# A change to a kernel

A Trainium2 kernel in raw Bass. Each change is traced through the code before it is run; then its result is given, and at the end why.

## The inputs

From the reference program:

~~~python
D_MODEL = 1024
BATCH = 1
SEQ = 128
DEPTH = 2
DEC_BATCH = 1
DEC_SEQ = 256
PAST_LEN = 128
GRID_W = 64
N_MIXERS = 2
N_SSD_LAYERS = (DEPTH + 1) // 2
N_GDN_LAYERS = DEPTH // 2
SSD_D_INNER = 2 * D_MODEL
SSD_HEADDIM = 64
SSD_HEADS = SSD_D_INNER // SSD_HEADDIM
SSD_GROUPS = 8
SSD_STATE = 128
SSD_CONV = 3
SSD_CHUNK = 128
SSD_XBC = SSD_D_INNER + 2 * SSD_GROUPS * SSD_STATE
SSD_IN = SSD_D_INNER + SSD_XBC + 2 * SSD_HEADS
GDN_K_HEADS = 8
GDN_V_HEADS = 16
GDN_HEAD_K = 128
GDN_HEAD_V = 128
GDN_QK = GDN_K_HEADS * GDN_HEAD_K
GDN_V = GDN_V_HEADS * GDN_HEAD_V
GDN_QKV = 2 * GDN_QK + GDN_V
GDN_CONV = 3
GDN_CHUNK = 64
GDN_IN = GDN_QKV + GDN_V + 4 * GDN_V_HEADS
D_FF = 2816
FFN_CONV = 3
DEEPNORM_ALPHA = (2.0 * DEPTH) ** 0.25
DEEPNORM_BETA = (8.0 * DEPTH) ** -0.25
LN_EPS = 1e-5
RMS_EPS = 1e-6
kernel_name = 'bidir_ssd_gdn_prefix_dit_step'
~~~

The reference program's inputs, by name, type and shape:

~~~text
x_prompt: float32 [1, 128, 1024]
x_sample: float32 [1, 256, 1024]
state_ssd_fwd: float32 [1, 1, 32, 64, 128]
state_ssd_bwd: float32 [1, 1, 32, 64, 128]
state_gdn_fwd: float32 [1, 1, 16, 128, 128]
state_gdn_bwd: float32 [1, 1, 16, 128, 128]
c: float32 [1, 1024]
c_ctx: float32 [1024]
w_ada: float32 [2, 1024, 6144]
b_ada: float32 [2, 6144]
ln_g: float32 [2, 2, 1024]
ln_b: float32 [2, 2, 1024]
ssd_w_in: float32 [1, 1024, 6208]
ssd_conv_w: float32 [1, 3, 4096]
ssd_conv_b: float32 [1, 4096]
ssd_dt_bias: float32 [1, 2, 32]
ssd_a_log: float32 [1, 2, 32]
ssd_d: float32 [1, 32]
ssd_norm_w: float32 [1, 2048]
ssd_w_out: float32 [1, 2048, 1024]
gdn_w_in: float32 [1, 1024, 6208]
gdn_conv_w: float32 [1, 3, 4096]
gdn_dt_bias: float32 [1, 2, 16]
gdn_a_log: float32 [1, 2, 16]
gdn_norm_w: float32 [1, 128]
gdn_w_out: float32 [1, 2048, 1024]
ffn_w_up: float32 [2, 1024, 5632]
ffn_conv_w: float32 [2, 3, 3, 2816]
ffn_conv_b: float32 [2, 2816]
ffn_w_down: float32 [2, 2816, 1024]
~~~

## The kernel

This version passes the check below. Parts that the changes do not touch are left out, as marked.

~~~python
from contextlib import ExitStack
import concourse.bass as bass
from concourse import mybir
F32 = mybir.dt.float32
F32R = mybir.dt.float32r
BF16 = mybir.dt.bfloat16
ALU = mybir.AluOpType
ACT = mybir.ActivationFunctionType
AX_X = mybir.AxisListType.X
P = 128
DEPTH = 2
D = 1024
DT = D // P
TOK = 384
NCH = TOK // P
CTX, LAT1, LAT2 = range(NCH)
GRID_W = 64
GRID_H = 256 // GRID_W
N_IN = 49
CONV_T = 32
# ... lines 21 to 31 left out
SSD_H, SSD_P, SSD_G = 32, 64, 8
GDN_H, GDN_KH = 16, 8
TRI = 32
RAW = 4
ADA_1 = 2 * DT
ADA_2 = 6 * DT
ADA_3 = 2 * ADA_T - ADA_1 - ADA_2
SPL = 2
VEC = {}
# ... lines 41 to 48 left out
MASKS = ("ident", "le", "ge", "gt", "lt", "ones")
class Idx:
# ... lines 51 to 59 left out
    def mod(self, m):
        assert self.i is None or self.step % m == 0
        return self.base % m
    def div(self, m):
        assert self.i is None or self.step % m == 0
        return Idx(self.base // m, self.i, self.step // m)
# ... lines 66 to 77 left out
        self.raw0, self.own0 = raw0, own0
def trunk(nc, io):
    ctx = ExitStack()
    with ctx:
        def sem(name):
            return ctx.enter_context(nc.semaphore(name))
# ... lines 84 to 96 left out
        masks = put("masks", [P, len(MASKS), P], F32)
# ... lines 98 to 116 left out
        proj0 = nc.sbuf_usable_end // 32 * 32 - nbytes([P, 48, TOK], F32)
        rows_at = proj0 - nbytes([P, P + 3], F32)
        arow = put("arow", [P, P], F32, at=rows_at)
        pick = put("pick", [P, P + 3], F32, at=rows_at)
        proj = put("proj", [P, 48, TOK], F32, at=proj0)
        conv_out = proj[:, 0:CONV_T, :]
        gate = proj[:, CONV_T:48, :]
# ... lines 124 to 130 left out
        def mask(name):
            return masks[:, MASKS.index(name), :]
        def v(name):
            a, b = VEC[name]
            return vec[:, a:b]
        eps = v("eps")
        ident, ones = mask("ident"), mask("ones")
        cond = v("cond").rearrange("p (k c) -> p k c", c=2)
        ps = ctx.enter_context(nc.psum_tensor("ps", [P, 8, 512], F32))
# ... lines 140 to 153 left out
        phase = {p.name: p for p in order}
        consts_in, masks_in, x_in = sem("consts_in"), sem("masks_in"), sem("x_in")
        raw_in = [sem(f"raw_in{s}") for s in range(RAW)]
        ada_used = sem("ada_used")
        hi_ready = sem("hi_ready")
        lo_ready = sem("lo_ready")
        blk_done = sem("blk_done")
        cond_zero, cond_silu = sem("cond_zero"), sem("cond_silu")
        ada_row, ada_tr = sem("ada_row"), sem("ada_tr")
        ada_ready = sem("ada_ready")
# ... lines 164 to 167 left out
        conv_silu = sem("conv_silu")
        gate_done = sem("gate_done")
        gated = sem("gated")
        resid = sem("resid")
# ... lines 172 to 174 left out
        f_silu = sem("f_silu")
# ... lines 176 to 180 left out
        dt_abs, dt_exp, dt_one, dt_ln, dt_rows, dt_tr, dt_tok, dt_cum, dt_dec, dt_last, dt_ch = (
# ... lines 182 to 188 left out
        def load_block(sp, p, j):
            b = j + p.raw0
            if j.i is not None or j.base >= RAW:
                sp.wait_ge(ada_used if p.kind == "ada" else lo_ready, (j + (p.own0 - RAW + 1)).val)
            elif b.base >= RAW:
                s, count = used(b.base - RAW)
                sp.wait_ge(s, count + 1)
            sp.dma_start(raw[:, b.mod(RAW), 0:p.kt * P], p.src[j.val]).then_inc(raw_in[b.mod(RAW)], 16)
# ... lines 197 to 199 left out
        def load_first(sp, p):
            for k in range(RAW):
                load_block(sp, p, Idx(k))
# ... lines 203 to 219 left out
        def in_runs(eng, lo, hi, one, runs):
            for a, b, more in runs:
# ... lines 222 to 224 left out
                def both(j, more=more):
                    one(j)
                    more(j)
                steps(eng, max(a, lo), min(b, hi), both)
                lo = min(b, hi)
            steps(eng, lo, hi, one)
        def multiply(pe, p, lo, hi, q, rhi, rlo, free, free0, banks, ready=None, runs=()):
# ... lines 232 to 254 left out
        def tile_done(eng, p, t, q=1):
            eng.wait_ge(blk_done, ((t + 1) * q + (p.own0 + SPL)).val)
        def staggered(eng, p, split, runs):
            for lo, hi, evacuate in runs:
                ahead = min(hi, p.n - 2)
                def both(s):
                    split(s + 2)
                    evacuate(s)
# ... lines 263 to 267 left out
        def ada_block(pe, b, bank, k, n):
            pe.wait_ge(raw_in[b.mod(RAW)], ((b.div(RAW) + 1) * 16).val)
            for t in range(DT):
                q = 32 * (t % 4)
                mm = pe.matmul(ps[q:q + 32, bank, 0:P], scond[:, t, ZW - 2 * k:ZW - 2 * k + 32],
                               raw[:, b.mod(RAW), t * P:(t + 1) * P], tile_position=(0, q),
                               start=(k == 0 and t < 4), stop=(k == n - 1 and t >= DT - 4))
            mm.then_inc(ada_used, 1)
        def ada_columns(pe, n, bank):
            pe.matmul(ps[:, bank, 0:2 * n], arow[:, :], v("fold")[:, 0:2 * n], start=True, stop=True).then_inc(ada_tr, 1)
        def ada_bias(dve, bank, first, n):
            return dve.tensor_tensor(ada_flat[:, bass.ds(first, n), :],
                                     ps[:, bank, 0:2 * n].rearrange("p (n c) -> p n c", c=2),
                                     v("b_ada")[:, bass.ds(first, n)].unsqueeze(2).to_broadcast([P, n, 2]), ALU.add)
# ... lines 282 to 290 left out
        def ada_rows(act, bank, n):
            act.activation(arow[:, :], ps[:, bank, 0:P], ACT.Copy).then_inc(ada_row, 1)
# ... lines 293 to 366 left out
        l_sq, l_mm, l_std, l_inv, l_bc, l_done = (sem(x) for x in ("l_sq", "l_mm", "l_std", "l_inv", "l_bc", "l_done"))
# ... lines 368 to 397 left out
        def in_act(act, lay):
# ... lines 399 to 420 left out
            else:
                def squared(f):
                    def both(t):
                        f(t)
                        l2_square(act, t + (-L2_SQUARE))
# ... lines 426 to 485 left out
        def back_dve(dve, n):
            def add(t):
# ... lines 488 to 519 left out
        def up_dve(dve, lay):
# ... lines 521 to 547 left out
            def product(j):
                t = j.div(2)
                dve.wait_ge(f_silu, (t + (FF_T * lay + 3)).val)
# ... lines 551 to 564 left out
        rows = put("rows", [P, 8, TOK], F32, at=hhi_at)
        NH = (SSD_H, GDN_H)
        NB = tuple(6 * n for n in NH)
        tok_s = small[:, 0:2 * NCH * 64].rearrange("p (k c n) -> p k c n", k=2, c=NCH)
        tok_g = small[:, 0:NCH * 64].rearrange("p (c n) -> p c n", c=NCH)
        dec_s = small[:, 384:384 + NCH * NB[0]].rearrange("p (c n) -> p c n", c=NCH)
        dec_g = small[:, 384:384 + NCH * NB[1]].rearrange("p (c n) -> p c n", c=NCH)
        wdt = small[:, 960:1152].rearrange("p (c n) -> p c n", c=NCH)
        DT_CH = 9
        def decay_act(act, lay):
# ... lines 575 to 577 left out
            act.activation(rows[32:64, 6, :], rows[32:64, 0, :], ACT.Exp, scale=-1.0).then_inc(dt_exp, 1)
            act.wait_ge(dt_one, lay + 1)
            act.activation(rows[0:64, 4, :], rows[0:64, 3, :], ACT.Ln).then_inc(dt_ln, 1)
# ... lines 581 to 584 left out
            i.then_inc(dt_dec, 1)
        def decay_dve(dve, lay):
# ... lines 587 to 592 left out
            tile_done(dve, phase[("ssd_in", "gdn_in")[lay]], Idx(48))
# ... lines 594 to 596 left out
            dve.tensor_scalar(r[3], r[2], 1.0, None, ALU.add).then_inc(dt_one, 1)
# ... lines 598 to 609 left out
            else:
                dve.tensor_scalar(rows[0:32, 1, :], rows[0:32, 7, :], ea[0:32, :], -1.0, ALU.mult, ALU.mult)
                dve.tensor_scalar(rows[32:64, 2, :], rows[32:64, 6, :], 1.0, None, ALU.add).then_inc(dt_one, 1)
                dve.wait_ge(dt_one, lay + 2)
                dve.reciprocal(rows[32:64, 1, :], rows[32:64, 2, :]).then_inc(dt_rows, 1)
            dve.wait_ge(dt_tr, lay + 1)
            w = (2 if lay == 0 else 1) * NCH * 64
            dve.tensor_copy(small[:, 0:w], ps[:, 1, 0:w]).then_inc(dt_tok, 1)
            dve.wait_ge(dt_dec, lay + 1)
            if lay == 0:
                dve.tensor_tensor(wdt, dec_s[:, :, 64:128], tok_s[:, 0], ALU.mult).then_inc(dt_last, 1)
        def decay_pe(pe, lay):
            pe.wait_ge(dt_rows, lay + 1)
            for k in range(2 if lay == 0 else 1):
                for c in range(NCH):
                    r = rows[0:64, (7, 1)[k] if lay == 0 else 1, c * P:(c + 1) * P]
                    mm = pe.transpose(ps[:, 1, (k * NCH + c) * 64:(k * NCH + c + 1) * 64], r, ident[0:64, 0:64])
# ... lines 627 to 629 left out
            for c in range(NCH):
                a = tok_s[:, 1, c, :] if lay == 0 else tok_g[:, c, 0:32]
                o = ps[:, 6 + c // 2, (c % 2) * NB[lay]:(c % 2 + 1) * NB[lay]]
                for k, (m, lo, hi) in enumerate((("le", 0, h), ("ge", h, 2 * h), ("gt", 0, h), ("lt", h, 2 * h))):
                    pe.matmul(o[:, k * h:(k + 1) * h], mask(m), a[:, lo:hi], start=True, stop=True)
                mm = pe.matmul(o[:, 4 * h:6 * h], ones, a[:, 0:2 * h], start=True, stop=True)
            mm.then_inc(dt_cum, 1)
        st = [scratch0]
# ... lines 638 to 912 stand in the diff
        def rms_act(act):
            std = small[:, 0:TOK]
            def square(t):
                act.wait_ge(rms_mm, (t + 1).val)
                act.activation(evac[:, t.mod(2) + 6, :], gate[:, t.val, :], ACT.Square).then_inc(rms_sq, 1)
# ... lines 918 to 920 left out
        def rms_pe(pe):
            pe.sem_inc(rms_mm, 2)
# ... lines 923 to 925 left out
        def mixer_hi(act, lay):
            def one(t):
                if lay == 0:
                    act.wait_ge(y_scaled, (t + 1).val)
                act.activation(yhi[:, t.val, :], gate[:, t.val, :], ACT.Copy).then_inc(y_hi, 1)
# ... lines 931 to 953 left out
        st[0] = scratch0
# ... lines 955 to 981 left out
        ge = put("ge", [P, 2, 512], F32, at=L_at)
# ... lines 983 to 990 left out
        (tri_in, tri_ready, g_zero, g_kkq, g_kqs, g_r, g_seg, g_e, g_et, g_kkb, g_n, g_qk, g_dg, g_pad, g_vt, g_vtok, g_kt,
         g_ktok, g_wk, g_kd, g_chain, g_ud, g_td, g_dgd, g_dga, g_w5, g_n5d, g_n5a, g_o5, g_o5d, g_o5a, g_w6, g_n6d,
         g_n6a, g_o6, g_fd, g_fa, g_tr, g_vna, g_vnd, g_wt, g_wta, g_wtd, g_s0, g_st, g_so, g_sout, g_sd, g_s1, g_qs,
         g_qm, g_om, g_tot, g_sq, g_sum, g_ss, g_rs, g_on, g_yt, g_v) = (sem(x) for x in (
# ... lines 995 to 1005 left out
        def col(t, c, first, d, i):
# ... lines 1007 to 1015 left out
        def gdn_sp(sp):
            p = phase["ada_late"]
            load_first(sp, p)
            sp.wait_ge(dt_dec, 2)
            for i in range(HG):
                if i:
                    sp.wait_ge(g_om, 3 * i)
                sp.dma_start(S0[:, :, :], io["s_gdn"][i]).then_inc(g_s0, 16)
# ... lines 1024 to 1028 left out
        def gdn_pe(pe):
# ... lines 1030 to 1042 left out
            def segments(i, c):
                bank = SEG_BANK[c]
                if i:
                    pe.wait_ge(g_tot, 3 * i - (1 if c == 0 else 0))
                pe.wait_ge(g_r, 3 * i + c + 1)
                pe.matmul(ps[:, bank, :], mask("le"), gr[:, c % 2, 0, :], start=True, stop=False)
                pe.matmul(ps[:, bank, :], mask("ge"), gr[:, c % 2, 1, :], start=False, stop=True).then_inc(g_seg, 1)
# ... lines 1050 to 1054 left out
            def token_rows(i):
                if i:
                    pe.wait_ge(g_v, 3 * i)
                for c in range(NCH):
                    if c == LAT2:
                        pe.wait_ge(g_kqs, 3 * i + 2)
                    for h in range(4):
                        mm = pe.transpose(ps[:, (1, 5, 2)[c], h * P:(h + 1) * P], proj[:, 16 + 4 * i + h, tokens(c)], ident)
                    mm.then_inc(g_vt, 1)
                for c in range(NCH):
                    pe.wait_ge(g_qk, 3 * i + (2, 2, 1)[c])
                    for k in range(2):
                        n = (c % 2) * 256 + k * P
                        mm = pe.transpose(ps[:, (3, 3, 4)[c], n:n + P], proj[:, 8 + 2 * i + k, tokens(c)], ident)
                    mm.then_inc(g_kt, 1)
            def conditioning(i):
                p = phase["ada_late"]
                pe.wait_ge(g_qk, 3 * i + 3)
                for n in range(ADA_L):
                    ada_block(pe, Idx(p.raw0 + ADA_L * i + n), 0, n, ADA_L)
                pe.wait_ge(ada_row, 1 + SSD_G + i + 1)
                ada_columns(pe, ADA_L, 0)
# ... lines 1077 to 1165 left out
            def outputs(i, c):
                pe.wait_ge(g_qm, 3 * i + c + 1)
                for h in range(4):
                    for d in range(2):
                        mm = pe.matmul(ps[:, (4, 4, 5)[c], h * P:(h + 1) * P], qkm[:, c % 2, d, h * P:(h + 1) * P],
                                       vn[:, TASKS.index((c, d)), h * P:(h + 1) * P], start=(d == 0), stop=(d == 1))
                mm.then_inc(g_om, 1)
            def back(i, c):
                pe.wait_ge(g_on, 3 * i + c + 1)
                if c == CTX:
                    pe.wait_ge(g_s1, 2 * i + 2)
                else:
                    pe.wait_ge(g_v, 3 * i + c)
                for h in range(4):
                    mm = pe.transpose(ps[:, 1, h * P:(h + 1) * P], ot[:, 2, h * P:(h + 1) * P], ident)
                mm.then_inc(g_yt, 1)
# ... lines 1182 to 1232 left out
        def gdn_act(act):
# ... lines 1234 to 1242 left out
            def decays(i, c):
                act.wait_ge(g_seg, 3 * i + c + 1)
                if c == LAT2:
                    act.wait_ge(g_n, 3 * i + 1)
                act.activation(ge[:, c % 2, :], ps[:, SEG_BANK[c], :], ACT.Exp).then_inc(g_e, 1)
# ... lines 1248 to 1317 left out
        def gdn_pool(pool):
            pool.wait_ge(dt_dec, 2)
            def decay_rows(i, c):
                if c == LAT2:
                    pool.wait_ge(g_seg, 3 * i + 1)
                elif i:
                    pool.wait_ge(g_st, 4 * i)
                for d, m in enumerate(("gt", "lt")):
                    a = pool.tensor_tensor(h4(gr[:, c % 2, d, :]), mask(m).unsqueeze(1).to_broadcast([P, 4, P]),
                                           heads4(col(tok_g, c, 0, d, i)), ALU.mult)
                a.then_inc(g_r, 1)
# ... lines 1329 to 1347 left out
            for i in range(HG):
# ... lines 1349 to 1367 left out
                def masked(c):
                    if c == CTX:
                        pool.wait_ge(g_wt, 4 * i + 4)
                    if c == LAT2:
                        pool.wait_ge(g_om, 3 * i + 1)
                    for d, m in enumerate(("le", "ge")):
                        a = pool.tensor_tensor(h4(qkm[:, c % 2, d, :]), h4(qkc[:, c, :]),
                                               mask(m).unsqueeze(1).to_broadcast([P, 4, P]), ALU.mult)
                    a.then_inc(g_qm, 1)
# ... lines 1377 to 1388 left out
        def gdn_dve(dve):
# ... lines 1390 to 1424 left out
            def invert_128(i):
# ... lines 1426 to 1449 left out
                lo, hi = slice(0, 64), slice(64, 128)
# ... lines 1451 to 1467 left out
            def total(i, c):
# ... lines 1469 to 1481 left out
                dve.tensor_reduce(ss[:, c, 0, :], h4(t), AX_X, ALU.add).then_inc(g_sum, 1)
                dve.wait_ge(g_sum, 3 * i + c + 1)
                dve.tensor_scalar(ss[:, c, 1, :], ss[:, c, 0, :], 1.0 / P, RMS_EPS, ALU.mult, ALU.add).then_inc(g_ss, 1)
            def normed(i, c):
# ... lines 1486 to 1488 left out
                dve.tensor_tensor(h4(ot[:, 2, :]), h4(ot[:, 0, :]), heads4(ss[:, c, 2, :]), ALU.mult).then_inc(g_on, 1)
            def gated_out(i, c):
                dve.wait_ge(g_yt, 3 * i + c + 1)
                z = gate[:, 4 * i:4 * i + 4, tokens(c)]
                dve.scalar_tensor_tensor(z, h4(ps[:, 1, :]), nw[:, 0:1], z, ALU.mult, ALU.mult).then_inc(g_v, 1)
            dve.wait_ge(g_zero, 1)
            for i in range(HG):
# ... lines 1496 to 1506 left out
                for d in range(2):
                    dve.wait_ge(g_st, 4 * i + 3 + d)
                    dve.wait_ge(g_sd, 2 * i + d + 1)
                    dve.tensor_tensor(S1[:, d, :], S1[:, d, :], ps[:, d, :], ALU.add).then_inc(g_s1, 1)
# ... lines 1511 to 1518 left out
                normed(i, LAT2)
            gated_out(HG - 1, LAT2)
            dve.wait_ge(ada_ready, ADA_MID + HG)
            ada_scale(dve, 1, 4).then_inc(ada_ready, 1)
        block = ctx.enter_context(nc.Block())
        @block.sync
        def _(sp):
            sp.dma_start(vec[:], io["vec"]).then_inc(consts_in, 16)
            load_first(sp, phase["ada_first"])
            sp.dma_start(masks[:], io["masks"]).then_inc(masks_in, 16)
            load_rest(sp, phase["ada_first"])
            sp.dma_start(xr[:], io["x"]).then_inc(x_in, 16)
            load_first(sp, phase["ssd_in"])
            sp.dma_start(tri32[:], io["negtri"]).then_inc(tri_in, 16)
            load_rest(sp, phase["ssd_in"])
            ssd_sp(sp)
            for name in ("ssd_out", "up0", "down0", "gdn_in"):
                load_weights(sp, phase[name])
            gdn_sp(sp)
            load_first(sp, phase["gdn_out"])
            load_rest(sp, phase["gdn_out"])
            for name in ("up1", "down1"):
                load_weights(sp, phase[name])
            sp.wait_ge(ln_x, 2 * DEPTH * DT)
# ... lines 1543 to 1549 stand in the diff
                split_lo(pool, phase[("ssd_in", "gdn_in")[lay]])
                (ssd_pool, gdn_pool)[lay](pool)
                for name in (("ssd_out", "gdn_out")[lay], f"up{lay}", f"down{lay}"):
                    split_lo(pool, phase[name])
# ... lines 1554 to 1560 stand in the diff
            act.activation(scond[:, :, ZW:ZW + 2], cond, ACT.Silu).then_inc(cond_silu, 1)
            ada_first_act(act)
            for lay in range(DEPTH):
                if lay == 0:
                    split_first(act, "ssd_in")
                modulate_hi(act, 2 * lay)
                if lay == 0:
                    act.wait_ge(tri_in, 16)
                    act.activation(negtri[:], tri32[:], ACT.Copy).then_inc(tri_ready, 1)
# ... lines 1570 to 1589 left out
        @block.tensor
        def _(pe):
            pe.sem_inc(blk_done, SPL)
# ... lines 1593 to 1606 left out
                up_pe(pe, lay)
                def hidden_ready(k):
                    pe.wait_ge(g_hi, 2 + FF_T * lay + k + 1)
                    pe.wait_ge(g_lo, FF_T * lay + k + 1)
                back_pe(pe, f"down{lay}", 2 * lay + 1, ghi, glo, hidden_ready)
                norm_pe(pe, 2 * lay + 1)
# ... lines 1613 to 1621 stand in the diff
                if lay == 0:
                    ada_first_dve(dve)
                    dve.wait_ge(masks_in, 16)
                modulate_lo(dve, 2 * lay)
                in_dve(dve, lay)
                decay_dve(dve, lay)
# ... lines 1628 to 1638 left out
def layouts(q):
# ... lines 1640 to 1650 left out
    def fill(name, a):
        lo, hi = VEC[name]
# ... lines 1653 to 1676 left out
    masks = np.stack([p == n, p <= n, p >= n, p > n, p < n, p >= 0 * n], 1).astype(np.float32)
    col, row = np.arange(TRI)[:, None], np.arange(TRI)[None, :]
# ... lines 1679 to 1686 left out
    s_ssd = np.stack([f["state_ssd_fwd"][0, 0], f["state_ssd_bwd"][0, 0]])
    s_ssd = s_ssd.reshape(2, SSD_G, 256, P).transpose(1, 3, 0, 2)
# ... lines 1689 to 1720 left out
~~~

## The check

Each version is built for the chip and then run in the instruction-level simulator with its race detector on. The run must end, and the outputs must be finite and agree with the reference within bounds. A version can fail by a data race, a semaphore race, a deadlock, NaN or inf, wrong values, a read of memory that it has not written, or a refusal by the build. The simulator fills memory that was never written with NaN and refuses most reads of bytes that still belong to an earlier tile.

## Change 1, to the kernel above

~~~diff
--- before.py
+++ after.py
@@ -638,275 +638,320 @@
         def tmp(name, shape, dt=F32):
             t = put(name, shape, dt, at=st[0])
             st[0] += nbytes([P] + list(shape[1:]), dt)
-            assert st[0] <= proj0, (name, st[0], proj0)
+            assert st[0] <= rows_at, (name, st[0], rows_at)
             return t
-        stg = tmp("stg", [P, 2, 4, TOK])
+        xtok = tmp("xtok", [P, 2, NCH, TOK])
         s0 = tmp("s0", [P, 2, 2, 256])
-        xtok = tmp("xtok", [P, 2, NCH, TOK])
         seg_r = tmp("seg_r", [P, 2, 2, 512])
-        e_s = tmp("e_s", [P, 2, 512])
+        gm_s = tmp("gm_s", [P, 6, 2, P])
         ge_s = tmp("ge_s", [P, 2, 2, 512])
-        gm_s = tmp("gm_s", [P, NCH, 2, P])
         xw = tmp("xw", [P, 2, 4, 256])
         sdec = tmp("sdec", [P, 2, 2, 256])
         s1 = tmp("s1", [P, 2, 2, 256])
         xdt = tmp("xdt", [P, 2, 2, 256])
-        inter = tmp("inter", [P, 512])
-        ytok = tmp("ytok", [P, 2, 256])
-        vtmp = tmp("vtmp", [P, 2, 2, P])
+        e_in = tmp("e_in", [P, 2, 2, 256])
+        y_in = tmp("y_in", [P, 2, 256])
         st_sb = tmp("st_sb", [P, 2, 512])
         ADA_G = ADA_2 // SSD_G
-        assert st[0] <= rows_at
-        s_stg = [sem(f"s_stg{k}") for k in range(2)]
+        s_s0 = [sem(f"s_s0{k}") for k in range(2)]
         s_out = [sem(f"s_out{k}") for k in range(2)]
-        (s_a, s_xtok, s_gm, s_r, s_seg, s_exp, s_ge, s_xw, s_st, s_dec, s_new, s_stout, s_xdt, s_mm, s_yc, s_y,
-         s_yt, s_vt, s_v) = (sem(x) for x in (
-             "s_a", "s_xtok", "s_gm", "s_r", "s_seg", "s_exp", "s_ge", "s_xw", "s_st", "s_dec", "s_new", "s_stout",
-             "s_xdt", "s_mm", "s_yc", "s_y", "s_yt", "s_vt", "s_v"))
-        s_it = sem("s_it")
-        def groups(eng, body):
-            with eng.Fori(0, SSD_G // 2) as i:
-                for b in range(2):
-                    body(Idx(b, i, 2), lambda c, b=b, i=i: Idx(3 * b + c, i, 6), b)
+        (s_a, s_xtok, s_gm, s_r, s_seg, s_exp, s_ge, s_xw, s_st, s_dec, s_new, s_stout, s_xdt, s_y, s_eb, s_ee, s_in,
+         s_fw, s_bw, s_sum, s_add, s_skip, s_v) = (sem(x) for x in (
+             "s_a s_xtok s_gm s_r s_seg s_exp s_ge s_xw s_st s_dec s_new s_stout s_xdt s_y s_eb s_ee s_in "
+             "s_fw s_bw s_sum s_add s_skip s_v").split())
         def tokens(c):
             return slice(c * P, (c + 1) * P)
         def heads(ap, n):
             return ap.unsqueeze(2).to_broadcast([P, 4, n])
         def h4(ap):
             return ap.rearrange("p (h n) -> p h n", h=4)
-        def stage(eng, g, b):
-            gg = g.val % SSD_G
-            eng.dma_start(stg[:, b, 0:2, :], proj[:, bass.ds(gg * 2, 2), :]).then_inc(s_stg[b], 16)
-            eng.dma_start(stg[:, b, 2, :], proj[:, gg + 16, :]).then_inc(s_stg[b], 16)
-            eng.dma_start(stg[:, b, 3, :], proj[:, gg + 24, :]).then_inc(s_stg[b], 16)
-            eng.dma_start(s0[:, b, :, :], io["s_ssd"][gg]).then_inc(s_stg[b], 16)
+        def both(k, c, g, n):
+            return (tok_s[:, k, c, :].rearrange("p (d h) -> p d h", d=2)[:, :, 4 * g:4 * g + 4]
+                    .unsqueeze(3).to_broadcast([P, 2, 4, n]))
+        def ssd_begin(eng):
+            eng.wait_ge(dt_last, 1)
+            eng.wait_ge(dt_dec, 1)
+            eng.wait_ge(conv_silu, 2 + CONV_T)
+            eng.wait_ge(blk_done, phase["ssd_in"].own0 + N_IN + SPL)
         def ssd_sp(sp):
             p = phase["ada_rest"]
-            sp.wait_ge(lo_ready, phase["ssd_in"].n)
-            def group(g, u, b):
-                def block(n):
-                    load_block(sp, p, Idx(ADA_G * b + n, g.i, 2 * ADA_G))
-                for n in range(4):
-                    block(n)
-                if b == 0:
-                    sp.wait_ge(conv_silu, 2 + CONV_T)
-                    sp.wait_ge(blk_done, phase["ssd_in"].own0 + N_IN + SPL)
-                    sp.wait_ge(dt_last, 1)
-                sp.wait_ge(s_v, (u(0) + 2).val)
-                stage(sp, g + 1, 1 - b)
-                block(4)
-                block(5)
-                sp.wait_ge(s_stout, (g + 1).val)
-                sp.dma_start(io["o_ssd"][g.val], st_sb[:, b, :].rearrange("p (d n) -> p d n", d=2)).then_inc(s_out[b], 16)
-            groups(sp, group)
+            load_first(sp, p)
+            ssd_begin(sp)
+            sp.dma_start(s0[:, 0, :, :], io["s_ssd"][0]).then_inc(s_s0[0], 16)
+            for g in range(SSD_G):
+                b = g % 2
+                if g + 1 < SSD_G:
+                    if g:
+                        sp.wait_ge(s_in, 2 * g)
+                        sp.wait_ge(s_dec, 2 * g)
+                    sp.dma_start(s0[:, 1 - b, :, :], io["s_ssd"][g + 1]).then_inc(s_s0[1 - b], 16)
+                sp.wait_ge(s_stout, g + 1)
+                sp.dma_start(io["o_ssd"][g], st_sb[:, b, :].rearrange("p (d n) -> p d n", d=2)).then_inc(s_out[b], 16)
+                for j in range(ADA_G * g + RAW, min(ADA_G * (g + 1) + RAW, ADA_2)):
+                    load_block(sp, p, Idx(j))
         def ssd_act(act):
-            act.wait_ge(conv_silu, 2 + CONV_T)
-            act.wait_ge(blk_done, phase["ssd_in"].own0 + N_IN + SPL)
-            act.wait_ge(dt_dec, 1)
-            act.wait_ge(dt_last, 1)
-            stage(act, Idx(0), 0)
-            def group(g, u, b):
-                act.wait_ge(s_stg[b], (g.div(2) * 64 + 64).val)
+            ssd_begin(act)
+            def token_rows(u):
+                g, c = u // 3, u % 3
+                act.wait_ge(s_a, u + 1)
+                if g >= 2:
+                    act.wait_ge(s_xdt, u - 5)
+                    act.wait_ge(s_st, 2 * g - 2)
+                act.activation(xtok[:, g % 2, c, :], ps[:, 0, 0:TOK], ACT.Copy).then_inc(s_xtok, 1)
+            def decays(u):
+                act.wait_ge(s_seg, u + 1)
+                act.activation(ps[:, 1 + u % 2, :], ps[:, 1 + u % 2, :], ACT.Exp).then_inc(s_exp, 1)
+            def state_out(g):
+                act.wait_ge(s_st, 2 * g + 1)
+                if g >= 2:
+                    act.wait_ge(s_out[g % 2], 16 * (g // 2))
+                act.activation(st_sb[:, g % 2, :], ps[:, 4, :], ACT.Copy).then_inc(s_stout, 1)
+            def entry_decays(g, k):
+                act.wait_ge(s_eb, 2 * g + k + 1)
+                if g:
+                    act.wait_ge(s_bw, 2 * g - 1 + k)
+                act.activation(e_in[:, k].rearrange("p d n -> p (d n)"), ps[:, 5 + k, :], ACT.Exp).then_inc(s_ee, 1)
+            for c in range(NCH):
+                token_rows(c)
+            decays(0)
+            for g in range(SSD_G):
+                more = g + 1 < SSD_G
+                decays(3 * g + 1)
+                state_out(g)
+                entry_decays(g, 0)
+                if more:
+                    token_rows(3 * g + 3)
+                decays(3 * g + 2)
+                entry_decays(g, 1)
+                if more:
+                    token_rows(3 * g + 4)
+                    token_rows(3 * g + 5)
+                    decays(3 * g + 3)
+                act.wait_ge(ada_used, ADA_1 + ADA_G * (g + 1))
+                act.wait_ge(ada_tr, g + 1)
+                ada_rows(act, 3, ADA_G)
+            for b in range(2):
+                act.wait_ge(s_out[b], 16 * (SSD_G // 2))
+            act.wait_ge(s_v, 3 * SSD_G)
+        def ssd_pool(pool):
+            ssd_begin(pool)
+            def decay_rows(u):
+                g, c = u // 3, u % 3
+                if u >= 2:
+                    pool.wait_ge(s_seg, u - 1)
+                pool.tensor_tensor(seg_r[:, u % 2].rearrange("p d (h n) -> p d h n", h=4),
+                                   masks[:, 1:3, :].unsqueeze(2).to_broadcast([P, 2, 4, P]), both(1, c, g, P),
+                                   ALU.mult).then_inc(s_r, 1)
+            def state_weights(g):
+                b = g % 2
+                if g >= 2:
+                    pool.wait_ge(s_st, 2 * g - 2)
                 for c in range(NCH):
-                    act.wait_ge(s_a, (u(c) + 1).val)
-                    act.wait_ge(s_xdt, (u(c) + 1).val)
-                    act.wait_ge(s_st, (u(c) + 1).val)
-                    act.activation(xtok[:, b, c, :], ps[:, c, 0:TOK], ACT.Copy).then_inc(s_xtok, 1)
-                act.wait_ge(s_st, (u(0) + 7).val)
-                act.wait_ge(s_out[b], (g.div(2) * 16 + 16).val)
-                act.activation(st_sb[:, b, :], ps[:, 7, :], ACT.Copy).then_inc(s_stout, 1)
-                for c in range(NCH):
-                    act.wait_ge(s_seg, (u(c) + 3).val)
-                    act.wait_ge(s_ge, (u(c) + 1).val)
-                    act.activation(e_s[:, u(c).mod(2), :], ps[:, 3, :], ACT.Exp).then_inc(s_exp, 1)
-                act.wait_ge(ada_used, (g * ADA_G + (ADA_1 + ADA_G)).val)
-                act.wait_ge(ada_tr, (g + 1).val)
-                ada_rows(act, 0, ADA_G)
-            groups(act, group)
-            for b in range(2):
-                act.wait_ge(s_stg[b], 64 * (SSD_G // 2 + 1 - b))
-                act.wait_ge(s_out[b], 16 * (SSD_G // 2 + 1))
-            act.wait_ge(s_v, 2 + 3 * SSD_G)
-        def ssd_pool(pool):
-            pool.wait_ge(dt_last, 1)
-            pool.wait_ge(blk_done, phase["ssd_in"].own0 + N_IN + SPL)
-            def group(g, u, b):
-                def dt_a(c, d):
-                    return tok_s[:, 1, c, bass.ds((g * 4 + 32 * d).val, 4)]
-                def segments(c):
-                    pool.wait_ge(s_seg, (u(c) + 1).val)
-                    m = ("le", "ge")
-                    for d in range(2):
-                        i = pool.tensor_tensor(h4(seg_r[:, u(c).mod(2), d, :]),
-                                               mask(m[d]).unsqueeze(1).to_broadcast([P, 4, P]), heads(dt_a(c, d), P), ALU.mult)
-                    i.then_inc(s_r, 1)
-                def x_dt(c):
-                    pool.wait_ge(s_xtok, (u(c) + 4).val)
-                    pool.wait_ge(s_mm, (u(c) + 1).val)
-                    for d in range(2):
-                        i = pool.tensor_tensor(h4(xdt[:, u(c).mod(2), d, :]), h4(xtok[:, b, c, 0:256]),
-                                               heads(tok_s[:, 0, c, bass.ds((g * 4 + 32 * d).val, 4)], SSD_P), ALU.mult)
-                    i.then_inc(s_xdt, 1)
-                def weighted(c, d, k):
-                    return pool.tensor_tensor(h4(xw[:, b, k, :]), h4(xtok[:, b, c, 0:256]),
-                                              heads(wdt[:, c, bass.ds((g * 4 + 32 * d).val, 4)], SSD_P), ALU.mult)
-                segments(0)
-                for c in range(NCH):
-                    pool.wait_ge(s_xtok, (u(c) + 4).val)
-                    pool.wait_ge(s_st, (u(c) + 1).val)
-                    if c == CTX:
-                        weighted(c, 0, 0)
-                    i = weighted(c, (1, 0, 1)[c], c + 1)
+                    pool.wait_ge(s_xtok, 3 * g + c + 1)
+                    for d, k in (((0, 0), (1, 1)), ((0, 2),), ((1, 3),))[c]:
+                        i = pool.tensor_tensor(h4(xw[:, b, k, :]), h4(xtok[:, b, c, 0:256]),
+                                               heads(wdt[:, c, 4 * g + 32 * d:4 * g + 32 * d + 4], SSD_P), ALU.mult)
                     i.then_inc(s_xw, 1)
-                pool.wait_ge(s_stg[b], (g.div(2) * 64 + 64).val)
+            def state_decay(g):
+                b = g % 2
+                pool.wait_ge(s_s0[b], 16 * (g // 2 + 1))
+                if g >= 2:
+                    pool.wait_ge(s_new, 2 * g - 2)
                 for d in range(2):
-                    pool.wait_ge(s_new, (g * 2 + (d + 1)).val)
                     pool.tensor_tensor(h4(sdec[:, b, d, :]), h4(s0[:, b, d, :]),
-                                       heads(dec_s[:, 1 + d, bass.ds((g * 4 + (128 + 32 * d)).val, 4)], SSD_P),
+                                       heads(dec_s[:, 1 + d, 4 * g + 128 + 32 * d:4 * g + 132 + 32 * d], SSD_P),
                                        ALU.mult).then_inc(s_dec, 1)
-                x_dt(0)
-                segments(1)
-                x_dt(1)
-                segments(2)
-                x_dt(2)
-            groups(pool, group)
+            def x_dt(u):
+                g, c = u // 3, u % 3
+                pool.wait_ge(s_xtok, u + 1)
+                if u >= 2:
+                    pool.wait_ge(s_y, u - 1)
+                pool.tensor_tensor(xdt[:, u % 2].rearrange("p d (h n) -> p d h n", h=4),
+                                   xtok[:, g % 2, c, 0:256].rearrange("p (h n) -> p h n", h=4).unsqueeze(1)
+                                   .to_broadcast([P, 2, 4, SSD_P]), both(0, c, g, SSD_P), ALU.mult).then_inc(s_xdt, 1)
+            decay_rows(0)
+            decay_rows(1)
+            state_weights(0)
+            state_decay(0)
+            for g in range(SSD_G):
+                u = 3 * g
+                x_dt(u)
+                decay_rows(u + 2)
+                x_dt(u + 1)
+                if g + 1 < SSD_G:
+                    decay_rows(u + 3)
+                x_dt(u + 2)
+                if g + 1 < SSD_G:
+                    decay_rows(u + 4)
+                    state_weights(g + 1)
+                    state_decay(g + 1)
         def ssd_pe(pe):
-            for s, n in ((s_seg, 2), (s_mm, 2), (s_st, 6), (s_yt, 2)):
-                pe.sem_inc(s, n)
-            def group(g, u, b):
-                pe.wait_ge(s_stg[b], (g.div(2) * 64 + 64).val)
-                for c in range(NCH):
-                    pe.wait_ge(s_xtok, (u(c) + 1).val)
-                    pe.wait_ge(s_gm, (u(c) + 1).val)
-                    for k in range(3):
-                        pe.transpose(ps[:, c, k * P:(k + 1) * P], stg[:, b, k, tokens(c)], ident)
-                    pe.matmul(ps[:, c, 3 * P:4 * P], stg[:, b, 2, tokens(c)], stg[:, b, 3, tokens(c)],
-                              start=True, stop=True).then_inc(s_a, 1)
-                def segment(c):
-                    pe.wait_ge(s_exp, (u(c) + 1).val)
-                    pe.wait_ge(s_r, (u(c) + 1).val)
-                    r = seg_r[:, u(c).mod(2)]
-                    pe.matmul(ps[:, 3, :], mask("gt"), r[:, 0, :], start=True, stop=False)
-                    pe.matmul(ps[:, 3, :], mask("lt"), r[:, 1, :], start=False, stop=True).then_inc(s_seg, 1)
-                def outputs(c):
-                    y = 5 + u(c).mod(2)
-                    pe.wait_ge(s_v, (u(c) + 1).val)
-                    pe.wait_ge(s_yc, (u(c) + 1).val)
-                    pe.wait_ge(s_ge, (u(c) + 3).val)
-                    pe.wait_ge(s_xdt, (u(c) + 7).val)
-                    if c != CTX:
-                        pe.wait_ge(s_new, (g * 2 + 6).val)
-                        f, w = (s0[:, b, 0, :], s1[:, b, 1, :]) if c == LAT1 else (s1[:, b, 0, :], s0[:, b, 1, :])
-                        pe.matmul(ps[:, 4, 0:256], stg[:, b, 3, tokens(c)], f, start=True, stop=True)
-                        pe.matmul(ps[:, 4, 256:512], stg[:, b, 3, tokens(c)], w, start=True, stop=True)
-                    for h in range(4):
-                        for d in range(2):
-                            mm = pe.matmul(ps[:, y, h * SSD_P:(h + 1) * SSD_P], ge_s[:, u(c).mod(2), d, h * P:(h + 1) * P],
-                                           xdt[:, u(c).mod(2), d, h * SSD_P:(h + 1) * SSD_P], start=(d == 0), stop=(d == 1))
-                    mm.then_inc(s_mm, 1)
-                def back(c):
-                    pe.wait_ge(s_y, (u(c) + 1).val)
-                    for k in range(2):
-                        i = pe.transpose(ps[:, 5 + u(c).mod(2), 256 + k * P:256 + (k + 1) * P],
-                                         ytok[:, u(c).mod(2), k * P:(k + 1) * P], ident)
-                    i.then_inc(s_yt, 1)
-                def ada_blocks(lo, hi):
-                    if lo == 0:
-                        pe.wait_ge(s_gm, (u(0) + 4).val)
-                    for n in range(lo, hi):
-                        ada_block(pe, Idx(ada0 + ADA_G * b + n, g.i, 2 * ADA_G), 0, n, ADA_G)
-                ada0 = phase["ada_rest"].raw0
-                pe.wait_ge(ada_ready, (g + 2).val)
-                segment(0)
-                ada_blocks(0, 2)
-                for c in range(NCH):
-                    pe.wait_ge(s_xw, (u(c) + 1).val)
-                    if c == CTX:
-                        pe.wait_ge(s_new, (g * 2 + 4).val)
-                    if c == LAT1:
-                        pe.wait_ge(s_stout, (g + 1).val)
-                    for d, k in (((0, 0), (1, 1)), ((0, 2),), ((1, 3),))[c]:
-                        mm = pe.matmul(ps[:, 7, d * 256:(d + 1) * 256], xtok[:, b, c, 256:384], xw[:, b, k, :],
+            ssd_begin(pe)
+            p = phase["ada_rest"]
+            def turn_rows(u):
+                g, c = u // 3, u % 3
+                if g == SSD_G:
+                    return
+                if u:
+                    pe.wait_ge(s_gm, u)
+                for n, t in enumerate((2 * g, 2 * g + 1, 16 + g)):
+                    pe.transpose(ps[:, 0, n * P:(n + 1) * P], proj[:, t, tokens(c)], ident)
+                pe.matmul(ps[:, 0, 3 * P:4 * P], proj[:, 16 + g, tokens(c)], proj[:, 24 + g, tokens(c)],
+                          start=True, stop=True).then_inc(s_a, 1)
+            def segment(u):
+                if u >= 2:
+                    pe.wait_ge(s_ge, u - 1)
+                pe.wait_ge(s_r, u + 1)
+                pe.matmul(ps[:, 1 + u % 2, :], mask("gt"), seg_r[:, u % 2, 0, :], start=True, stop=False)
+                pe.matmul(ps[:, 1 + u % 2, :], mask("lt"), seg_r[:, u % 2, 1, :], start=False, stop=True).then_inc(s_seg, 1)
+            def states(g):
+                b = g % 2
+                for n, rows in enumerate((((CTX, 0, 0), (CTX, 1, 1)), ((LAT1, 0, 2), (LAT2, 1, 3)))):
+                    if g:
+                        pe.wait_ge(s_bw, 2 * g - 1 + n)
+                    pe.wait_ge(s_xw, 3 * g + 1 + 2 * n)
+                    for c, d, k in rows:
+                        mm = pe.matmul(ps[:, 4 + n, d * 256:(d + 1) * 256], xtok[:, b, c, 256:384], xw[:, b, k, :],
                                        start=True, stop=True)
                     mm.then_inc(s_st, 1)
-                ada_blocks(2, 3)
-                segment(1)
-                outputs(0)
-                ada_blocks(3, 4)
-                segment(2)
-                outputs(1)
-                ada_blocks(4, 5)
-                back(0)
-                outputs(2)
-                ada_blocks(5, 6)
-                back(1)
-                back(2)
-                pe.wait_ge(ada_row, (g + 2).val)
-                pe.wait_ge(s_exp, (u(2) + 2).val)
+            def entry_decays(g, k):
+                c = LAT1 + k
+                if k == 0:
+                    pe.wait_ge(s_stout, g + 1)
+                else:
+                    pe.wait_ge(s_new, 2 * g + 2)
+                for d, m in enumerate(("le", "ge")):
+                    for h in range(4):
+                        n, r, col = (2 * d + h // 2) * P, 64 * (h % 2), 4 * g + 32 * d + h
+                        mm = pe.matmul(ps[r:r + 64, 4 + k, n:n + P], tok_s[:, 1, c, col:col + 1].to_broadcast([P, SSD_P]),
+                                       mask(m), tile_position=(0, r), start=True, stop=True)
+                mm.then_inc(s_eb, 1)
+            def entry(g, k):
+                b, c = g % 2, LAT1 + k
+                pe.wait_ge(s_ee, 2 * g + k + 1)
+                if k == 0:
+                    pe.wait_ge(s_s0[b], 16 * (g // 2 + 1))
+                    pe.wait_ge(s_new, 2 * g + 2)
+                for d, s in enumerate((s0, s1) if c == LAT1 else (s1, s0)):
+                    for q in range(2):
+                        mm = pe.matmul(ps[:, 5 + k, (2 * d + q) * P:(2 * d + q + 1) * P], s[:, b, d, q * P:(q + 1) * P],
+                                       proj[:, 24 + g, tokens(c)], start=True, stop=True)
+                mm.then_inc(s_in, 1)
+            def outputs(u):
+                if u >= 2:
+                    pe.wait_ge(s_v, u - 1)
+                pe.wait_ge(s_ge, u + 1)
+                pe.wait_ge(s_xdt, u + 1)
+                for q in range(2):
+                    for d in range(2):
+                        for h in (2 * q, 2 * q + 1):
+                            r = 64 * (h % 2)
+                            mm = pe.matmul(ps[r:r + 64, 6 + u % 2, q * P:(q + 1) * P],
+                                           xdt[:, u % 2, d, h * SSD_P:(h + 1) * SSD_P],
+                                           ge_s[:, u % 2, d, h * P:(h + 1) * P], tile_position=(0, r),
+                                           start=(d == 0), stop=(d == 1))
+                mm.then_inc(s_y, 1)
+            def conditioning(g, lo, hi):
+                if lo == 0:
+                    pe.wait_ge(ada_ready, g + 2)
+                for n in range(lo, hi):
+                    ada_block(pe, Idx(p.raw0 + ADA_G * g + n), 3, n, ADA_G)
+            for c in range(NCH):
+                turn_rows(c)
+            segment(0)
+            for g in range(SSD_G):
+                u = 3 * g
+                segment(u + 1)
+                states(g)
+                conditioning(g, 0, 2)
+                entry_decays(g, 0)
+                outputs(u)
+                turn_rows(u + 3)
+                segment(u + 2)
+                entry_decays(g, 1)
+                conditioning(g, 2, 4)
+                entry(g, 0)
+                turn_rows(u + 4)
+                outputs(u + 1)
+                turn_rows(u + 5)
+                if g + 1 < SSD_G:
+                    segment(u + 3)
+                entry(g, 1)
+                conditioning(g, 4, 6)
+                outputs(u + 2)
+                pe.wait_ge(ada_row, g + 2)
                 ada_columns(pe, ADA_G, 3)
-            groups(pe, group)
         def ssd_dve(dve):
-            zg, dskip = gate, v("d_skip")
-            def group(g, u, b):
-                for c in range(NCH):
-                    dve.wait_ge(s_xtok, (u(c) + 4).val)
-                    for d, m in enumerate(("le", "ge")):
-                        i = dve.tensor_tensor(gm_s[:, c, d, :], ps[:, c, 3 * P:4 * P], mask(m), ALU.mult)
-                    i.then_inc(s_gm, 1)
-                def decayed(c):
-                    dve.wait_ge(s_exp, (u(c) + 2).val)
-                    dve.wait_ge(s_mm, (u(c) + 1).val)
-                    dve.wait_ge(s_gm, (u(c) + 4).val)
-                    for d in range(2):
-                        i = dve.tensor_tensor(h4(ge_s[:, u(c).mod(2), d, :]), h4(e_s[:, u(c).mod(2), :]),
-                                              gm_s[:, c, d, :].unsqueeze(1).to_broadcast([P, 4, P]), ALU.mult)
-                    i.then_inc(s_ge, 1)
-                def combine(c):
-                    k = u(c).mod(2)
-                    dve.wait_ge(s_mm, (u(c) + 3).val)
-                    dve.wait_ge(s_yt, (u(c) + 1).val)
-                    y = ps[:, 5 + k, 0:256]
-                    if c == CTX:
-                        dve.tensor_copy(ytok[:, k, :], y).then_inc(s_y, 1)
-                        dve.sem_inc(s_yc, 1)
-                        return
-                    dve.wait_ge(s_y, u(c).val)
-                    for d in range(2):
-                        i = dve.tensor_tensor(h4(inter[:, d * 256:(d + 1) * 256]), h4(ps[:, 4, d * 256:(d + 1) * 256]),
-                                              heads(dec_s[:, c, bass.ds((g * 4 + 32 * d).val, 4)], SSD_P), ALU.mult)
-                    i.then_inc(s_yc, 1)
-                    dve.wait_ge(s_yc, (u(c) + 2).val)
-                    dve.tensor_tensor(inter[:, 0:256], inter[:, 0:256], inter[:, 256:512], ALU.add).then_inc(s_it, 1)
-                    dve.wait_ge(s_it, (g * 2 + c).val)
-                    dve.tensor_tensor(ytok[:, k, :], y, inter[:, 0:256], ALU.add).then_inc(s_y, 1)
-                def gated_out(c):
-                    dve.wait_ge(s_yt, (u(c) + 3).val)
-                    dve.wait_ge(s_v, (u(c) + 1).val)
-                    for k in range(2):
-                        i = dve.scalar_tensor_tensor(vtmp[:, u(c).mod(2), k, :], stg[:, b, k, tokens(c)], dskip[:, bass.ds((g * 2 + k).val, 1)],
-                                                     ps[:, 5 + u(c).mod(2), 256 + k * P:256 + (k + 1) * P], ALU.mult, ALU.add)
-                    i.then_inc(s_vt, 1)
-                    dve.wait_ge(s_vt, (u(c) + 1).val)
-                    z = zg[:, bass.ds((g * 2).val, 2), tokens(c)]
-                    dve.tensor_tensor(z, z, vtmp[:, u(c).mod(2)], ALU.mult).then_inc(s_v, 1)
-                dve.wait_ge(s_st, (u(2) + 7).val)
+            dskip = v("d_skip")
+            ssd_begin(dve)
+            dve.wait_ge(gate_done, 20)
+            n_skip = [0]
+            def masked(u):
+                if u >= 3 * SSD_G:
+                    return
+                dve.wait_ge(s_xtok, u + 1)
+                dve.tensor_tensor(gm_s[:, u % 6], ps[:, 0, 3 * P:4 * P].unsqueeze(1).to_broadcast([P, 2, P]),
+                                  masks[:, 1:3, :], ALU.mult).then_inc(s_gm, 1)
+            def decayed(u):
+                dve.wait_ge(s_exp, u + 1)
+                dve.wait_ge(s_gm, u + 1)
+                if u >= 2:
+                    dve.wait_ge(s_y, u - 1)
+                dve.tensor_tensor(ge_s[:, u % 2].rearrange("p d (h n) -> p d h n", h=4),
+                                  h4(ps[:, 1 + u % 2, :]).unsqueeze(1).to_broadcast([P, 2, 4, P]),
+                                  gm_s[:, u % 6].unsqueeze(2).to_broadcast([P, 2, 4, P]), ALU.mult).then_inc(s_ge, 1)
+            def new_state(g):
+                b = g % 2
+                dve.wait_ge(s_st, 2 * g + 2)
+                if g >= 2:
+                    dve.wait_ge(s_in, 2 * g - 2)
                 for d in range(2):
-                    dve.wait_ge(s_dec, (g * 2 + (d + 1)).val)
-                    dve.tensor_tensor(s1[:, b, d, :], sdec[:, b, d, :], ps[:, 7, d * 256:(d + 1) * 256],
+                    dve.wait_ge(s_dec, 2 * g + d + 1)
+                    dve.tensor_tensor(s1[:, b, d, :], sdec[:, b, d, :], ps[:, 5, d * 256:(d + 1) * 256],
                                       ALU.add).then_inc(s_new, 1)
-                decayed(0)
-                decayed(1)
-                combine(0)
-                decayed(2)
-                combine(1)
-                gated_out(0)
-                combine(2)
-                gated_out(1)
-                gated_out(2)
-                dve.wait_ge(ada_tr, (g + 2).val)
-                ada_bias(dve, 3, (g * ADA_G + ADA_1).val, ADA_G).then_inc(ada_ready, 1)
-            dve.wait_ge(gate_done, 20)
-            groups(dve, group)
+            def entered(g, k):
+                n = 2 * g + k
+                f, w = ps[:, 5 + k, 0:256], ps[:, 5 + k, 256:512]
+                dve.wait_ge(s_in, n + 1)
+                dve.tensor_tensor(w, w, e_in[:, k, 1, :], ALU.mult).then_inc(s_fw, 1)
+                dve.tensor_tensor(y_in[:, k, :], f, e_in[:, k, 0, :], ALU.mult).then_inc(s_fw, 1)
+                dve.wait_ge(s_fw, 2 * n + 2)
+                dve.tensor_tensor(y_in[:, k, :], y_in[:, k, :], w, ALU.add).then_inc(s_bw, 1)
+            def gated_out(u):
+                g, c = u // 3, u % 3
+                y = ps[:, 6 + u % 2, 0:256]
+                dve.wait_ge(s_y, u + 1)
+                if c:
+                    dve.wait_ge(s_bw, 2 * g + c)
+                    dve.tensor_tensor(y, y, y_in[:, c - 1, :], ALU.add).then_inc(s_add, 1)
+                    dve.wait_ge(s_add, 2 * g + c)
+                for k in range(2):
+                    i = dve.scalar_tensor_tensor(y[:, k * P:(k + 1) * P], proj[:, 2 * g + k, tokens(c)],
+                                                 dskip[:, 2 * g + k:2 * g + k + 1], y[:, k * P:(k + 1) * P], ALU.mult, ALU.add)
+                i.then_inc(s_skip, 1)
+                dve.wait_ge(s_skip, u + 1)
+                z = gate[:, 2 * g:2 * g + 2, tokens(c)]
+                dve.tensor_tensor(z, z, y.rearrange("p (k n) -> p k n", k=2), ALU.mult).then_inc(s_v, 1)
+            for c in range(NCH):
+                masked(c)
+            decayed(0)
+            for g in range(SSD_G):
+                u = 3 * g
+                decayed(u + 1)
+                new_state(g)
+                gated_out(u)
+                masked(u + 3)
+                decayed(u + 2)
+                entered(g, 0)
+                masked(u + 4)
+                gated_out(u + 1)
+                masked(u + 5)
+                if g + 1 < SSD_G:
+                    decayed(u + 3)
+                entered(g, 1)
+                gated_out(u + 2)
+                dve.wait_ge(ada_tr, g + 2)
+                ada_bias(dve, 3, ADA_1 + ADA_G * g, ADA_G).then_inc(ada_ready, 1)
             dve.wait_ge(ada_ready, 2 + SSD_G)
             for lay, part in ((0, 4), (1, 1)):
                 ada_scale(dve, lay, part).then_inc(ada_ready, 1)
@@ -1543,7 +1588,7 @@
             sp.dma_start(io["y"], xr[:]).then_inc(out_done, 16)
             sp.wait_ge(out_done, 16)
             for b in range(2):
-                sp.wait_ge(s_out[b], 16 * (SSD_G // 2 + 1))
+                sp.wait_ge(s_out[b], 16 * (SSD_G // 2))
         @block.gpsimd
         def _(pool):
             for lay in range(DEPTH):
@@ -1554,7 +1599,7 @@
         @block.scalar
         def _(act):
             act.sem_inc(g_hi, 2)
-            for s, n in ((s_xtok, 3), (s_exp, 1), (conv_silu, 2), (f_silu, 2)):
+            for s, n in ((conv_silu, 2), (f_silu, 2)):
                 act.sem_inc(s, n)
             act.wait_ge(consts_in, 16)
             act.wait_ge(cond_zero, 1)
@@ -1613,9 +1658,7 @@
         @block.vector
         def _(dve):
             dve.memset(scond[:, :, :], 0.0).then_inc(cond_zero, 1)
-            for s, n in ((resid, 2), (s_gm, 3), (s_ge, 2), (s_xdt, 6), (s_new, 4), (s_yc, 1), (s_v, 2),
-                         (s_out[0], 16), (s_out[1], 16),
-                         (l_done, 4)):
+            for s, n in ((resid, 2), (l_done, 4)):
                 dve.sem_inc(s, n)
             dve.wait_ge(consts_in, 16)
             for lay in range(DEPTH):
~~~

### Trace

1. Hunks, in order.
   - Tile list: `stg`, `e_s`, `inter`, `ytok`, `vtmp` go. `e_in`, `y_in` and a six-slot `gm_s` arrive. `xtok` moves first, and the limit is now `rows_at` on every tile.
   - Semaphores: `s_stg`, `s_it`, `s_mm`, `s_yc`, `s_yt`, `s_vt` go. `s_s0`, `s_eb`, `s_ee`, `s_in`, `s_fw`, `s_bw`, `s_sum`, `s_add`, `s_skip` arrive. Counts now start at zero.
   - `ssd_sp`, `ssd_act`, `ssd_pool`, `ssd_pe`, `ssd_dve`: unrolled Python loops over 8 groups and 24 chunks. PSUM use is bank 0 for turned rows, 1 and 2 for segments, 3 for conditioning, and 4 to 7 for states, entry decays, entries and outputs.

2. Space. Per partition, in bytes: xtok 9216, s0 4096, seg_r 8192, gm_s 6144, ge_s 8192, xw 8192, sdec 4096, s1 4096, xdt 4096, e_in 4096, y_in 2048, st_sb 4096, in all 66560. The old list had stg 12288, s0 4096, xtok 9216, seg_r 8192, e_s 4096, ge_s 8192, gm_s 3072, xw 8192, sdec 4096, s1 4096, xdt 4096, inter 2048, ytok 2048, vtmp 2048 and st_sb 4096, in all 79872. The new list is smaller, so the assert holds for these tiles.

3. Seeds against waits. `s_out[b]` receives four transfers of 16, hence 64, which equals `16 * (SSD_G // 2)`. The seeded `s_v` 2 is gone, and the final ACT wait is `3 * SSD_G` = 24, matching 24 chunks. Waits that would need history sit behind `if g`, `if g >= 2`, `if u` or `if u >= 2`. The removed seeds have no leftover waiter in the printed lines.

4. Bank 0. `turn_rows(0)` posts `s_a` 1, ACT copies and posts `s_xtok` 1, `masked(0)` waits for it and posts `s_gm` 1, and `turn_rows(1)` waits `s_gm` 1. The ACT read and the DVE read are serial, and the next PE write follows both. The middle case u = 12 waits `s_gm` 12, with the same chain. The last call is `turn_rows(24)`, which returns at `g == SSD_G`. Bank 0 is ordered.

5. Banks 1 and 2. PE writes 1 + u % 2, `decays` exponentiates in place after `s_seg` u+1, `decayed` reads after `s_exp` u+1, and segment u+2 waits `s_ge` u+1. `seg_r[u % 2]` is refilled after `s_seg` u-1, which covers chunk u-2. Clean.

6. Operand rules. Could a vector instruction take two PSUM tensors? `entered` pairs `w` with `e_in` and `y_in` with `w`; `gated_out` pairs `y` with `y_in`, then `proj`, then `z`. One PSUM input each, and the PSUM writes are fp32. Pool touches only SBUF. The 64-column tiles at 0 and 64 match their output start partitions. In `outputs`, each (q, half) accumulates d = 0 then d = 1, and the two halves are in different quadrants, so a start does not clear a sum still open.

7. Banks 4 and 5, group 0. `states(0)` writes bank 4 + n: bank 4 for n = 0, bank 5 for n = 1. ACT `state_out(0)` reads bank 4. DVE `new_state(0)` reads `ps[:, 5, d * 256:(d + 1) * 256]`. PE `entry_decays(0, 0)` waits `s_stout` 1, writes `ps[r:r + 64, 4 + k, n:n + P]`, that is bank 4, and posts `s_eb` 1. Does ACT read what PE wrote? ACT has `act.activation(e_in[:, k]..., ps[:, 5 + k, :], ACT.Exp)`, which for k = 0 is bank 5. Bank 5 then holds the LAT states, not the cumulative decays. The indices disagree: PE writes 4 and 5, ACT reads 5 and 6.

8. Ordering that follows from step 7. PE `entry_decays(0, 1)` writes bank 5 after `pe.wait_ge(s_new, 2)`, which is DVE's read. Is the ACT read of bank 5 ordered before it? ACT's read would be signalled by `s_ee` 1. Between the two entry decays PE runs `outputs(0)` (waits `s_ge` 1, `s_xdt` 1), `turn_rows(3)` (`s_gm` 3) and `segment(2)` (`s_ge` 1, `s_r` 3). `s_ge` 1 rests on `s_exp` 1, posted before the loop. `s_gm` 3 rests on `s_xtok` 3, also before it. `s_new` 2 follows `decayed(1)`, hence `s_exp` 2, posted by `decays(1)`, which precedes `state_out` on ACT. `s_stout` 1 precedes the read as well. Conditioning waits concern raw loads and `ada_ready`. No wait covers `s_ee`; the first is in `entry(0, 0)`, after the write. PE's write of bank 5 and ACT's read of it are unordered.

9. The same pair also meets DVE: `new_state(0)` reads bank 5 after `s_st` 2 while ACT's read waits only `s_eb` 1. The Trainium skill on PSUM says two engines in one bank and quadrant collide, reads against reads included. Nothing separates these either.

10. k = 1. ACT reads bank 6 after `s_eb` 2. `outputs(0)` wrote `6 + u % 2` = 6, and DVE `gated_out(0)` rewrites `y` in bank 6 in place after `s_y` 1. `gated_out(0)` comes after `new_state(0)` on DVE, so `s_new` 2 does not cover it, and ACT's `token_rows(3)` needs only `s_a` 4. Another unordered read and write. Columns 384 to 511 of bank 6 may hold nothing earlier; the deciding lines are left out.

11. Values. `entry(0, 0)` writes bank 5 over the k = 1 decays, which nobody read. `e_in` is therefore the exponential of states and of chunk outputs, so the inter-chunk term is wrong on every schedule, and an overflow is possible. `entry(0, 1)` writes bank 6, then `outputs(2)` writes bank 6 columns 0:256 after `s_v` 1 with no wait on `s_bw` 2, so PE can overwrite `f` before `entered(0, 1)` reads it. A further race.

12. Remaining places. `s0[1-b]` reload for g+1 waits `s_in` 2g and `s_dec` 2g, the last readers of group g-1. `xtok` reuse waits `s_xdt` u-5 and `s_st` 2g-2. `st_sb` waits `s_out`. `s1` waits `s_in` 2g-2. No circular wait appears: `entry_decays(0, 1)` needs `new_state(0)`, which needs `decays(1)`, which needs `segment(1)`, issued earlier.

13. Weighing. Steps 8 to 11 give unordered accesses in banks 5 and 6 in the very first group, independent of data. Wrong values follow too, but only at the final comparison, while the race detector should object during group 0. A read of unwritten PSUM columns is possible yet rests on unseen lines. The forecast is a data race.

Verdict before the run: it fails with a data race (chance of passing: 3 in 100).

### Result

The version failed with a data race.

~~~text
PsumBankConflict: PSUM bank conflict (core 0): Activation READ(ps) and the earlier DVE READ(ps) both use PSUM bank 5, partitions 0-31, and nothing orders them: the earlier instruction is DVE instruction #176 and engine Activation is only synchronized with DVE instructions through #171.
Prior Instruction I-10531 : DVE TensorTensor wait:S[s_dec]>=2 out=[dt.float32@s1_81_set+256:[[1024, 128], [1, 256]]] in=[dt.float32@sdec_80_set+256:[[1024, 128], [1, 256]], dt.float32@ps_set+2816:[[4096, 128], [1, 256]]] op=AluOpType.add  update:S[s_new]++1
Current Instruction I-1804 : ACT Activation wait:S[s_eb]>=1 out=[dt.float32@e_in_83_set:[[1024, 128], [1, 512]]] in=[dt.float32@ps_set+2560:[[4096, 128], [1, 512]], 0, 1, 0] func=ActivationFunctionType.Exp  update:S[s_ee]++1
~~~

## Trying a fix

Steps 7 and 9 found this: in bank 5, the ACT read after `s_eb` 1 is unordered with `new_state(0)`, DVE #176. Waits `s_stout`, `s_new` and `s_bw` fit banks `4 + k`, so ACT's `entry_decays`, PE's `entry` and DVE's `entered` must use those.

~~~diff
--- before.py
+++ after.py
@@ -711,5 +711,5 @@
                 if g:
                     act.wait_ge(s_bw, 2 * g - 1 + k)
-                act.activation(e_in[:, k].rearrange("p d n -> p (d n)"), ps[:, 5 + k, :], ACT.Exp).then_inc(s_ee, 1)
+                act.activation(e_in[:, k].rearrange("p d n -> p (d n)"), ps[:, 4 + k, :], ACT.Exp).then_inc(s_ee, 1)
             for c in range(NCH):
                 token_rows(c)
@@ -835,5 +835,5 @@
                 for d, s in enumerate((s0, s1) if c == LAT1 else (s1, s0)):
                     for q in range(2):
-                        mm = pe.matmul(ps[:, 5 + k, (2 * d + q) * P:(2 * d + q + 1) * P], s[:, b, d, q * P:(q + 1) * P],
+                        mm = pe.matmul(ps[:, 4 + k, (2 * d + q) * P:(2 * d + q + 1) * P], s[:, b, d, q * P:(q + 1) * P],
                                        proj[:, 24 + g, tokens(c)], start=True, stop=True)
                 mm.then_inc(s_in, 1)
@@ -912,5 +912,5 @@
             def entered(g, k):
                 n = 2 * g + k
-                f, w = ps[:, 5 + k, 0:256], ps[:, 5 + k, 256:512]
+                f, w = ps[:, 4 + k, 0:256], ps[:, 4 + k, 256:512]
                 dve.wait_ge(s_in, n + 1)
                 dve.tensor_tensor(w, w, e_in[:, k, 1, :], ALU.mult).then_inc(s_fw, 1)
~~~

Each bank now passes through states, its reader, decays, exponential, entry and `entered`, with `s_stout` or `s_new`, `s_eb`, `s_ee`, `s_in` and `s_bw` between them. The next `states` waits for the matching `s_bw`. Banks 6 and 7 belong to `outputs` alone. No count, wait or tile size changes, and the queues show no circular wait. The remaining risk is a second fault hidden by the first, at the phase edges or in left-out lines. Chance of passing: 87 in 100.

The patched version passed the check.

The pass confirms the three index changes together; none was tested alone, and the patched version was not run on a chip. The patch cures the fault: ACT, PE and DVE now use the bank that holds the entry decays. It adds no wait and takes back no part of the change. The lines printed show no further place to mend in these banks.

## Why change 1 failed

The deciding rule comes from the Trainium skill's page on PSUM: two engines in one bank and quadrant must be ordered, reads against reads included.

Before the change, both state readers used bank 7, but PE wrote the LAT states only after `s_stout`, so ACT's copy came before DVE's read. Products with the entering state went to bank 4, which DVE scaled with `dec_s` from SBUF; `s_yc` guarded the next write.

A chip could be harmed: by the page, if the two reads fall at the same time, they mostly get wrong data and the run returns error 1004. The wrong bank also spoils the inter-chunk term (not run).

The trace in hindsight. The forecast of a data race was right. Step 7 found the index mismatch, and step 9 named the very pair in the message.

Two claims are false. Step 4 calls `turn_rows(24)` the last call; in the last group u is 21, so `turn_rows(25)` and `turn_rows(26)` follow it and return the same way, and bank 0 stays ordered. Step 11 says the k = 1 decays were ones "which nobody read"; ACT's k = 0 read of bank 5 is unordered with that PE write, as step 8 shows, so it may read them. The values stay wrong either way.

The byte sums 66560 and 79872 recount correctly. Step 10's remark on columns 384 to 511 rested on left-out lines.

Of the races named, the first result settles that of step 9 only. The races of steps 8, 10 and 11 were not reported; the patched version lacks them, since it moves these accesses to banks 4 and 5, where `s_eb`, `s_new`, `s_ee`, `s_in` and `s_bw` order them.

To carry over. When a change moves a value through PSUM between engines, write down the bank index at each producer and consumer, and check that any two accesses by different engines to one bank and quadrant are ordered, reads against reads included.
